# A change to a kernel

A Trainium2 kernel in Tile for eight cores. Each change is traced through the code before it is run; then its result is given, and at the end why.

## The inputs

From the reference program:

~~~python
D_MODEL = 1024
BATCH = 1
SEQ = 1024
DEPTH = 1
CHUNK = 64
Q_BLOCK = 128
A_HEADS = 8
A_HEAD_DIM = D_MODEL // 16
A_WIDTH = A_HEADS * A_HEAD_DIM
POOL_WINDOWS = (2, 4, 8, 16)
POOL_GROUPS = len(POOL_WINDOWS)
POOL_WIDTH = D_MODEL // 4
POOL_GROUP_DIM = POOL_WIDTH // POOL_GROUPS
CONV_WIDTH = D_MODEL // 4
CONV_K = 3
N_BRANCH = 3
MIX_WIDTH = A_WIDTH + POOL_WIDTH + CONV_WIDTH
D_FF = 4 * D_MODEL
RMS_EPS = 1e-6
NEG_INF = -1e30
IN_COLS = 3 * A_WIDTH + A_HEADS + POOL_WIDTH + 3 * CONV_WIDTH + N_BRANCH * D_MODEL
kernel_name = 'hybrid_fox_pool_conv_block'
_drawn_inputs = setup_float32
def setup_float32(seed: int = 0) -> dict:
    key = jax.random.key(0)
    ks = jax.random.split(key, 20)
    def nrm(k, shape, std):
        return jax.random.normal(k, shape, jnp.float32) * std
    d = D_MODEL
    branch_row_scale = jnp.concatenate([
        jnp.full((A_WIDTH,), A_WIDTH ** -0.5, jnp.float32),
        jnp.full((POOL_WIDTH,), POOL_WIDTH ** -0.5, jnp.float32),
        jnp.full((CONV_WIDTH,), CONV_WIDTH ** -0.5, jnp.float32)])
    return {
        'x': nrm(ks[0], (BATCH, SEQ, d), 1.0),
        'c': nrm(ks[1], (BATCH, d), 1.0),
        'w_ada': nrm(ks[2], (DEPTH, d, 6 * d), 0.5 * d ** -0.5),
        'b_ada': nrm(ks[3], (DEPTH, 6 * d), 0.02),
        'g_mix_pre': 1.0 + nrm(ks[4], (DEPTH, d), 0.05),
        'g_mix_post': 1.0 + nrm(ks[5], (DEPTH, d), 0.05),
        'g_ff_pre': 1.0 + nrm(ks[6], (DEPTH, d), 0.05),
        'g_ff_post': 1.0 + nrm(ks[7], (DEPTH, d), 0.05),
        'w_in': nrm(ks[8], (DEPTH, d, IN_COLS), d ** -0.5),
        'b_f': 3.0 + nrm(ks[9], (DEPTH, A_HEADS), 0.1),
        'w_pool': nrm(ks[10], (DEPTH, POOL_GROUPS, POOL_GROUP_DIM, POOL_GROUP_DIM), POOL_GROUP_DIM ** -0.5),
        'pool_scale': 1.0 + nrm(ks[11], (DEPTH, POOL_WIDTH), 0.1),
        'conv_w': nrm(ks[12], (DEPTH, CONV_K, CONV_WIDTH), CONV_K ** -0.5),
        'w_branch': nrm(ks[13], (DEPTH, MIX_WIDTH, d), 1.0) * branch_row_scale[None, :, None],
        'w_out': nrm(ks[14], (DEPTH, d, d), d ** -0.5),
        'w_ff1': nrm(ks[15], (DEPTH, d, D_FF), d ** -0.5),
        'w_ff2': nrm(ks[16], (DEPTH, D_FF, d), D_FF ** -0.5),
    }
def setup_float32(seed=0):
    import zlib
    import numpy as np
    out = dict(_drawn_inputs(seed))
    spreads = {}
    factors = {'g_mix_post': 3.491,
     'g_ff_pre': 3.494,
     'g_ff_post': 4.117,
     'b_f': 64.0,
     'pool_scale': 3.445}
    for name, (base, spread) in spreads.items():
        noise = np.random.default_rng([zlib.crc32(name.encode()), seed]).standard_normal(out[name].shape)
        drawn = base * np.exp(spread * noise) if base else spread * noise
        out[name] = __import__('jax').numpy.asarray(drawn.astype(out[name].dtype))
    for name, factor in factors.items():
        out[name] = (out[name] * factor).astype(out[name].dtype)
    return out
def setup_inputs():
    return {k: jnp.asarray(v).astype(jnp.bfloat16) for k, v in setup_float32(0).items()}
~~~

## The kernel

This version passes the check below. Lines that stand in the diff are not repeated here, as marked.

~~~python
import contextlib
import ml_dtypes
import numpy as np
import concourse.bass as bass
from concourse import mybir
from concourse.replica_groups import get_cc_xor_peer_info
BF = mybir.dt.bfloat16
F32 = mybir.dt.float32
ALU = mybir.AluOpType
ACT = mybir.ActivationFunctionType
ENG = mybir.EngineType
EPS = 1e-6
NEG = -1e30
NAT = 193
def input_shard_spec():
    cores = ("core_a", "core_b", "hbm")
    return {
        "c": (None, cores),
        "w_ada": (None, cores, None),
        "w_ff1": (None, None, "hbm"),
        "w_ff2": (None, "hbm", None),
    }
def _consts():
    bf = ml_dtypes.bfloat16
    i = np.arange(128)
    ident = np.eye(128, dtype=np.float32)
    mask_qk = np.where(i[None, :] > i[:, None], NEG, 0.0)
    mask_kq = mask_qk.T.copy()
    def shift(k):
        return (i[:, None] == i[None, :] - k).astype(np.float32), (i[:, None] == i[None, :] - k + 128).astype(np.float32)
    s1, s1x = shift(1)
    s2, s2x = shift(2)
    cb = np.concatenate([ident, mask_qk, mask_kq, s1, s2, s1x, s2x], axis=1).astype(bf)
    band = np.zeros((8, 128, 4, 128), np.float32)
    for h in range(8):
        w = (2, 4, 8, 16)[h // 2]
        d = i[None, :] - i[:, None]
        main = ((d >= 0) & (d < w)).astype(np.float32)
        cross = ((d + 128 >= 0) & (d + 128 < w)).astype(np.float32)
        band[h, :, 0] = main / w - ident
        band[h, :, 1] = cross / w
        first = main / np.minimum(i[None, :] + 1, w) - ident
        hi = first.astype(bf).astype(np.float32)
        band[h, :, 2] = hi
        band[h, :, 3] = first - hi
    cf = np.concatenate([np.triu(np.ones((128, 128), np.float32)), np.ones((128, 128), np.float32)], axis=1)
    return cb, cf, band.reshape(8, 128, 512).astype(bf)
def kernel(tc, ins, outs):
    nc = tc.nc
    G8 = [list(range(8))]
    cb_np, cf_np, band_np = _consts()
    d_cb = nc.inline_tensor(cb_np, name="c_cb")
    d_cf = nc.inline_tensor(cf_np, name="c_cf")
    d_band = nc.inline_tensor(band_np, name="c_band")
    x_d = ins["x"][0]
    w_in = ins["w_in"][0]
    w_in_v = w_in.rearrange("(t p) c -> p t c", p=128)
    w_ada = ins["w_ada"][0]
    wbr_v = ins["w_branch"][0].rearrange("(t p) c -> p t c", p=128)
    wout_v = ins["w_out"][0].rearrange("(t p) c -> p t c", p=128)
    wf1_v = ins["w_ff1"][0].rearrange("(t p) c -> p t c", p=128)
    wf2_v = ins["w_ff2"][0].rearrange("(t p) c -> p t c", p=128)
    out_d = outs[0][0]
    pe, dve, act, gp = nc.tensor, nc.vector, nc.scalar, nc.gpsimd
    with contextlib.ExitStack() as es:
        es.enter_context(nc.allow_non_contiguous_dma(reason="small parameter loads"))
        es.enter_context(nc.allow_low_precision(reason="bf16 matmul operands"))
        sb = es.enter_context(tc.sbuf_pool(name="sb", bufs=1))
        ps = es.enter_context(tc.psum_pool(name="ps", bufs=1))
        def pa(shape, dt=F32, nm="pa"):
            return ps.tile(shape, dt, name=nm, tag="a", bufs=3)
        def pq1(shape, dt=F32, nm="pq1"):
            return ps.tile(shape, dt, name=nm, tag="q", bufs=1)
        def pb(nm="pb"):
            return ps.tile([128, 1024], F32, name=nm, tag="b", bufs=2)
        free = []
        def exchange(out, in_, **kw):
            r = free.pop(0)
            inc = bc.remote_dma_broadcast_einops(out, in_, remote_sem=r, **kw)
            bc.wait_inc(r, inc, acquire=[out])
        def peer_of(arm, xor):
            p = get_cc_xor_peer_info(arm.logical, xor)
            return dict(pid=p.peer_pid, routing_id=p.peer_routing_id, dma_engine_mask=p.peer_dma_mask)
        def swap(cc, sem, out, in_):
            for arm in tc.SwitchCoreId([ENG.Pool], n=128):
                cc.remote_dma(out, in_, remote_sem=sem, **peer_of(arm, 1))
            cc.wait_inc(sem, 16, acquire=[out])
        ld = nc.sync.dma_start
        es.enter_context(tc.manual_schedule(engines={ENG.PE, ENG.Activation, ENG.DVE, ENG.Pool, ENG.SP}))
# ... lines 90 to 105 stand in the diff
            gp.dma_start(out=vrow[48 + 8 * n : 56 + 8 * n], in_=ins[nm][0].rearrange("(t c) -> t c", c=128))
# ... lines 107 to 119 stand in the diff
        for i in range(5, 8):
            ld(out=xt[:, i], in_=xv[:, i])
        bfb = sb.tile([128, 1], BF, name="bfb")
        ld(out=bfb[:], in_=ins["b_f"][:, bass.ds(pid, 1)].broadcast_to([128, 1]))
        cwr = sb.tile([128, 3, 32], BF, name="cwr")
        ld(out=cwr[:], in_=ins["conv_w"][:, :, bass.ds(pid * 32, 32)].broadcast_to([128, 3, 32]))
        wg = sb.tile([128, 3, 8, 128], BF, name="wg", tag="wg")
        ld(out=wg[:, 1], in_=w_in_v[:, :, bass.ds(pid * 128 + 2568 + 1024, 128)])
        cf = sb.tile([128, 256], F32, name="cf")
        ld(out=cf[:], in_=d_cf[:, :])
        ld(out=cb[:, 1:7].rearrange("p a b -> p (a b)"), in_=d_cb[:, 128:896])
        ld(out=wg[:, 2], in_=w_in_v[:, :, bass.ds(pid * 128 + 2568 + 2048, 128)])
        band = sb.tile([128, 4, 128], BF, name="band")
        ld(out=band[:].rearrange("p a b -> p (a b)"), in_=d_band[bass.ds(pid, 1), :, :].rearrange("o p c -> p (o c)"))
        ld(out=wg[:, 0], in_=w_in_v[:, :, bass.ds(pid * 128 + 2568, 128)])
        wpl = sb.tile([128, 2, 128], BF, name="wpl")
        dve.memset(wpl[:], 0.0)
        for g in range(4):
            q = (g % 2) * 64
            ld(out=wpl[q : q + 64, g // 2, q : q + 64], in_=ins["w_pool"][0, g])
        psc = sb.tile([128, 2], BF, name="psc")
        ld(out=psc[:], in_=ins["pool_scale"][0].rearrange("(b p) -> p b", p=128))
        for i in range(4):
            ld(out=wa2[:, i * 1024 : i * 1024 + 1024], in_=w_ada[:, 2048 + i * 1024 : 3072 + i * 1024])
        xown = sb.tile([128, 1024], BF, name="xown")
        ld(out=xown[:], in_=x_d[bass.ds(pid * 128, 128), :])
        wbr = sb.tile([128, 8, 1024], BF, name="wbr", tag="wbr")
        for t in (4, 5, 6, 7, 0, 1, 2, 3):
            ld(out=wbr[:, t], in_=wbr_v[:, t])
# ... lines 149 to 198 stand in the diff
        gp.memset(QT[64:128], 0.0)
        gp.memset(KT[64:128], 0.0)
        gp.memset(QT[64:67], 1.0)
        gp.memset(KT[96:98], 1.0)
        gp.memset(V[:, :, 64:65], 1.0)
        hT = sb.tile([128, 8, 1024], BF, name="hT", tag="D")
        ss = sb.tile([128, 8], F32, name="ss")
        dg = sb.tile([128, 8, 128], BF, name="dg")
        def stats(i, eng):
            sq = sb.tile([128, 1024], BF, name="sq", tag="sq" if eng is act else "sq2")
            if eng is act:
                act.activation(sq[:], xt[:, i], ACT.Square, accum_out=ss[:, i : i + 1])
            else:
# ... lines 212 to 219 stand in the diff
            dst = hT[:, t, hf * 512 : hf * 512 + 512]
            if eng is act:
                act.activation(dst, p, ACT.Identity, scale=A1[:, t : t + 1], bias=B1[:, t : t + 1])
            else:
# ... lines 224 to 239 stand in the diff
        dve.tensor_tensor(m1[:], m1[:], vT[:, 0:16], ALU.add)
        B1 = m1[:, 0:8]
        dve.scalar_tensor_tensor(A1[:], m1[:, 8:16], 1.0, vT[:, 48:56], ALU.add, ALU.mult)
        for t in range(8):
            modulate(t, 0, pbank[t], act if t % 2 else dve)
        fn = sb.tile([128, 8], F32, name="fn")
# ... lines 246 to 273 stand in the diff
                dve.tensor_copy(cu[:, i2], p[:, :, 97:129])
# ... lines 275 to 297 stand in the diff
        def gate(n, hf):
            p = pa([128, 512], F32, "pg")
# ... lines 300 to 316 stand in the diff
        cum = sb.tile([128, 8], F32, name="cum")
        c3 = sb.tile([128, 8, 3], BF, name="c3")
        dve.tensor_copy(c3[:, :, 0], pcum[:])
        dve.tensor_tensor(cum[:], pcum[:], c3[:, :, 0], ALU.subtract)
# ... lines 321 to 335 stand in the diff
        pcs = sb.tile([128, 8, 2, 32], BF, name="pcs")
        pp = pq1([128, 2, 8, 32], F32, "pp")
        pe.matmul(pp[:, 0, 1:8], lhsT=band[:, 0], rhs=up[:, 1:8], start=True, stop=False)
        pe.matmul(pp[:, 0, 1:8], lhsT=band[:, 1], rhs=up[:, 0:7], start=False, stop=True)
        pe.matmul(pp[:, 0, 0], lhsT=band[:, 2], rhs=up[:, 0], start=True, stop=False)
        pe.matmul(pp[:, 0, 0], lhsT=band[:, 3], rhs=up[:, 0], start=False, stop=True)
        pe.matmul(pp[:, 1], lhsT=ident, rhs=cuk[:, 0], start=True, stop=False)
        for k in (1, 2):
            pe.matmul(pp[:, 1, 1:8], lhsT=cb[:, 4 + k], rhs=cuk[:, k, 0:7], start=False, stop=False)
        for k in (1, 2):
            pe.matmul(pp[:, 1], lhsT=cb[:, 2 + k], rhs=cuk[:, k], start=False, stop=k == 2)
        negm = sb.tile([128, 8], F32, name="negm")
        nm2 = sb.tile([128, 8, 2], BF, name="nm2")
        def s_max(i):
            n = (i + 1) * 128
            p = pa([128, 512], F32, "pS") if i < 4 else pb("pS")
            q = slice(i * 128, i * 128 + 128)
            for c0 in range(0, n, 512):
                c1 = min(n, c0 + 512)
                pe.matmul(p[:, c0:c1], lhsT=QT[0:67, q], rhs=KT[0:67, c0:c1], start=True, stop=c1 != n)
            pe.matmul(p[:, q], lhsT=ident, rhs=mask_qk, start=False, stop=True)
            dve.tensor_reduce(negm[:, i : i + 1], p[:, 0:n], mybir.AxisListType.X, ALU.max, negate=True)
        def m_split(hf):
            sl = slice(hf * 4, hf * 4 + 4)
            dve.tensor_copy(nm2[:, sl, 0], negm[:, sl])
            dve.tensor_tensor(nm2[:, sl, 1], negm[:, sl], nm2[:, sl, 0], ALU.subtract)
        def m_rows(hf):
            p = pq1([128, 512], F32, "pm")
            for i in range(4):
                pe.matmul(p[96:98, i * 128 : (i + 1) * 128], lhsT=nm2[:, hf * 4 + i], rhs=ident, start=True, stop=True)
            act.copy(QT[96:98, hf * 512 : hf * 512 + 512], p[96:98])
        PT = sb.tile([128, 8, 1024], BF, name="PT", tag="E")
        snd = sb.tile([128, 8, 64], BF, name="snd")
        def s_exp(hf, js):
            for j in js:
                k = slice(j * 128, j * 128 + 128)
                c0 = max(j * 128, hf * 512)
                c1 = hf * 512 + 512
                p = pa([128, 512], F32, "pST")
                o = c0 - hf * 512
                diag = c0 == j * 128
                pe.matmul(p[:, o:512], lhsT=KT[0:98, k], rhs=QT[0:98, c0:c1], start=True, stop=not diag)
                if diag:
                    pe.matmul(p[:, o : o + 128], lhsT=ident, rhs=mask_kq, start=False, stop=True)
                act.activation(PT[:, j, c0:c1], p[:, o:512], ACT.Exp)
        def p_v(hf):
            po = pq1([128, 4, 65], F32, "po")
            for i in range(4):
                q = slice((hf * 4 + i) * 128, (hf * 4 + i) * 128 + 128)
                for j in range(hf * 4 + i + 1):
                    pe.matmul(po[:, i], lhsT=PT[:, j, q], rhs=V[:, j], start=j == 0, stop=j == hf * 4 + i)
            rs = sb.tile([128, 4, 1], F32, name="rs", bufs=2)
            dve.reciprocal(rs[:], po[:, :, 64:65])
            dve.tensor_tensor(snd[:, hf * 4 : hf * 4 + 4], po[:, :, 0:64], rs[:].broadcast_to([128, 4, 64]), ALU.mult)
        for i in range(4):
            s_max(i)
        m_split(0)
        act.copy(pcs[:, :, 0], pp[:, 0])
# ... lines 394 to 411 stand in the diff
        A2 = sb.tile([128, 8], F32, name="A2")
        B2 = m2[:, 8:16]
# ... lines 414 to 423 stand in the diff
        wpT = sb.tile([128, 2, 128], BF, name="wpT")
        pw = pa([128, 2, 128], BF, "pwp")
        for b_ in range(2):
# ... lines 427 to 468 stand in the diff
            p = pb("pbr")
            p4 = p[:].rearrange("p (f b r) -> p f b r", f=4, b=2)
            for df in range(4):
                fs = slice((f + df) * 128, (f + df) * 128 + 128)
                for t in range(2):
                    pe.matmul(p4[:, df, 0], lhsT=wb2[:, t, fs], rhs=brT[:, 4 + t], start=t == 0, stop=t == 1)
                for t in range(2):
# ... lines 476 to 487 stand in the diff
                fs = slice((f + df) * 128, (f + df) * 128 + 128)
                for t in range(4):
# ... lines 490 to 518 stand in the diff
        dve.tensor_scalar(dg2[:, 0], ident, r2, None, ALU.mult)
        dve.tensor_scalar(dg2[:, 1], ident, r2, rs_, ALU.mult, ALU.mult)
        h2T = sb.tile([128, 2, 8, 128], BF, name="h2T")
        yrcv = sb.tile([128, 1024], BF, name="yrcv")
        fall = sb.tile([128, 2, 8, 512], BF, name="fall", tag="wbr")
        p2p = es.enter_context(tc.collective(replica_groups=G8, shared_outs=[h2T[:, 1], yrcv[:], fall[:]], sems=6))
        for q in range(2):
            pT = pa([128, 4, 128], F32, "ph2")
            for t in range(4):
                fs = slice((q * 4 + t) * 128, (q * 4 + t) * 128 + 128)
                pe.matmul(pT[:, t], lhsT=xown[:, fs], rhs=dg2[:, 0], start=True, stop=False)
                pe.matmul(pT[:, t], lhsT=yg[:, fs], rhs=dg2[:, 1], start=False, stop=True)
            for t in range(4):
                tt = q * 4 + t
                if q:
                    dve.tensor_scalar(h2T[:, 0, tt], pT[:, t], A2[:, tt : tt + 1], B2[:, tt : tt + 1], ALU.mult, ALU.add)
                else:
                    act.activation(h2T[:, 0, tt], pT[:, t], ACT.Identity, scale=A2[:, tt : tt + 1], bias=B2[:, tt : tt + 1])
        swap(p2p, p2p.sems[0], h2T[:, 1], h2T[:, 0])
        x1 = sb.tile([128, 1024], F32, name="x1", tag="wa1")
        dve.scalar_tensor_tensor(x1[:], yg[:], rs_, xown[:], ALU.mult, ALU.add)
        hid = sb.tile([128, 2, 16, 128], BF, name="hid", tag="wa2")
        for rw in range(2):
            for c4 in range(4):
                p = pa([128, 4, 128], F32, "pf1")
                for c in range(4):
                    ch = (c4 * 4 + c) * 128
                    for t in range(8):
                        pe.matmul(p[:, c], lhsT=wf1[ch // 1024][:, t, ch % 1024 : ch % 1024 + 128], rhs=h2T[:, rw, t], start=t == 0, stop=t == 7)
                rl = sb.tile([128, 4, 128], BF, name="rl", bufs=2)
                act.activation(rl[:], p[:], ACT.Relu)
                dve.tensor_tensor(hid[:, rw, c4 * 4 : c4 * 4 + 4], rl[:], rl[:], ALU.mult)
        def ff2(p, rw, hf, more):
            for c in range(16):
                pe.matmul(p, lhsT=hid[:, rw, c], rhs=wf2[c // 8][:, c % 8, hf * 512 : hf * 512 + 512], start=c == 0, stop=c == 15 and not more)
        ysnd = sb.tile([128, 1024], BF, name="ysnd")
        for hf in range(2):
            p = pa([128, 512], F32, "py2")
            ff2(p[:], 1, hf, False)
            if hf:
                dve.tensor_copy(half(ysnd, hf), p[:])
            else:
                act.copy(half(ysnd, hf), p[:])
        swap(p2p, p2p.sems[1], yrcv[:], ysnd[:])
        s2 = sb.tile([128, 2], F32, name="s2")
        b2 = sb.tile([128, 1], F32, name="b2")
        tmp = sb.tile([128, 2, 512], BF, name="tmp")
        p2 = [pa([128, 512], F32, f"pz{hf}") for hf in range(2)]
        for hf in range(2):
            ff2(p2[hf][:], 0, hf, True)
            pe.matmul(p2[hf][:], lhsT=ident, rhs=half(yrcv, hf), start=False, stop=True)
            j1 = sb.tile([128, 512], BF, name="j1", tag="sq")
            act.activation(j1[:], p2[hf][:], ACT.Square, accum_out=s2[:, hf : hf + 1])
            if hf == 0:
                dve.tensor_scalar(b2[:], s2[:, 0:1], 1.0 / 1024, EPS, ALU.mult, ALU.add)
            dve.tensor_tensor(tmp[:, hf], p2[hf][:], half(gall[:, 1], hf), ALU.mult)
        rsqrt(s2[:, 1:2], s2[:, 1:2], b2[:])
        fin = sb.tile([128, 2, 512], BF, name="fin")
        out_v = out_d.rearrange("(r p) c -> p r c", p=128)
        for hf in range(2):
            dve.scalar_tensor_tensor(fin[:, hf], tmp[:, hf], s2[:, 1:2], half(x1, hf), ALU.mult, ALU.add)
        for arm in tc.SwitchCoreId([ENG.Pool, ENG.SP], n=128):
            rank = arm.logical % 8
            if rank == 0:
                ld(out=out_v[:, 0], in_=fin[:].rearrange("p a b -> p (a b)"))
                for die in range(2):
                    for hf in range(2):
                        rows = slice(1, 4) if die == 0 else slice(4, 8)
                        p2p.wait_inc(p2p.sems[2 + die * 2 + hf], (3 * 16, 4 * 8)[die], acquire=[fall[:, hf, rows]])
                        ld(out=out_v[:, rows, hf * 512 : hf * 512 + 512], in_=fall[:, hf, rows])
            else:
                for hf in range(2):
                    p2p.remote_dma(fall[:, hf, rank], fin[:, hf], remote_sem=p2p.sems[2 + rank // 4 * 2 + hf], **peer_of(arm, rank))
~~~

## The check

Each version is built for the chip and then run in the instruction-level simulator with its race detector on. The run must end, and the outputs must be finite and agree with the reference within bounds. A version can fail by a data race, a semaphore race, a deadlock, NaN or inf, wrong values, a read of memory that it has not written, or a refusal by the build. The simulator fills memory that was never written with NaN and refuses most reads of bytes that still belong to an earlier tile. Tile gives a tile its slot at its first write; tiles of one tag take their slots in the order in which the code first writes them, while other ready work may be reordered; a deadlock over slots is found when the kernel is built.

## Change 1, to the kernel above

~~~diff
--- before.py
+++ after.py
@@ -90,16 +90,17 @@
         act.preload_act_table_set("natural_log_exp_and_others")
         ccol = sb.tile([128, 1], BF, name="ccol")
         ld(out=ccol[:], in_=ins["c"][0].rearrange("(p o) -> p o", o=1))
+        wa1 = sb.tile([128, 2048], BF, name="wa1", tag="wa1")
+        wa2 = sb.tile([128, 4096], BF, name="wa2", tag="wa2")
+        ld(out=wa1[:, 0:1024], in_=w_ada[:, 0:1024])
+        ld(out=wa1[:, 1024:2048], in_=w_ada[:, 1024:2048])
         xt = sb.tile([128, 8, 1024], BF, name="xt", tag="B")
         xv = x_d.rearrange("(t p) c -> p t c", p=128)
         ld(out=xt[:, 0], in_=xv[:, 0])
         ld(out=xt[:, 1], in_=xv[:, 1])
-        wa1 = sb.tile([128, 2048], BF, name="wa1", tag="wa1")
-        wa2 = sb.tile([128, 4096], BF, name="wa2", tag="wa2")
-        ld(out=wa1[:, 0:1024], in_=w_ada[:, 0:1024])
-        ld(out=wa1[:, 1024:2048], in_=w_ada[:, 1024:2048])
         cb = sb.tile([128, 7, 128], BF, name="cb")
         ld(out=cb[:, 0], in_=d_cb[:, 0:128])
+        ident, mask_qk, mask_kq = cb[:, 0], cb[:, 1], cb[:, 2]
         vrow = sb.tile([80, 128], BF, name="vrow")
         gp.dma_start(out=vrow[0:48], in_=ins["b_ada"][0].rearrange("(j c) -> j c", c=128))
         for n, nm in enumerate(("g_mix_pre", "g_mix_post", "g_ff_pre", "g_ff_post")):
@@ -107,13 +108,53 @@
         ld(out=xt[:, 2], in_=xv[:, 2])
         ld(out=xt[:, 3], in_=xv[:, 3])
         pid = nc.sync.partition_id()
+        hold = sb.tile([1, 2, 64], F32, name="hold")
+        m1 = sb.tile([128, 16], F32, name="m1")
+        m1m = sb.tile([128, 16], F32, name="m1m")
+        ev1 = sb.tile([128, 8, 16], F32, name="ev1")
+        ev2 = sb.tile([128, 8, 32], F32, name="ev2")
+        pcr = sb.tile([128, 2, 8, 32], BF, name="pcr")
+        grcv = sb.tile([128, 8, 3, 128], BF, name="grcv")
+        rcv = sb.tile([128, 8, 64], BF, name="rcv")
+        bc_block = tc.collective(replica_groups=G8, shared_outs=[ev1[:], ev2[:], pcr[:], grcv[:], rcv[:]], sems=6)
+        bc = bc_block.__enter__()
+        free += list(bc.sems)
+        ones = sb.tile([128, 128], BF, name="ones")
+        dve.memset(ones[:], 1.0)
+        epsc = sb.tile([128, 2], F32, name="epsc")
+        dve.memset(epsc[:, 0:1], EPS)
+        dve.memset(epsc[:, 1:2], 4.0 * EPS)
+        eps1, eps4 = epsc[:, 0:1], epsc[:, 1:2]
+        wz = sb.tile([128, 512], BF, name="wz")
+        dve.memset(wz[:], 0.0)
+        def warm(n):
+            p = pa([128, 512], F32, "warm")
+            for _ in range(n):
+                pe.matmul(p[:], lhsT=ones[:], rhs=wz[:], start=True, stop=True)
+        def rsqrt(out, in_, bias):
+            act.activation(out, in_, ACT.Ln, scale=1.0 / 1024, bias=bias)
+            act.activation(out, out, ACT.Exp, scale=-0.5)
+        th = sb.tile([128, 1], F32, name="th")
+        act.activation(th[:], ccol[:], ACT.Exp, scale=-1.0)
+        sc = sb.tile([128, 1], BF, name="sc")
+        dve.tensor_scalar(th[:], th[:], 1.0, None, ALU.add)
+        dve.reciprocal(th[:], th[:])
+        dve.tensor_tensor(sc[:], th[:], ccol[:], ALU.mult)
+        def mod_part(w, n, mine, every):
+            p = pq1([128, n], F32, "pmod")
+            for j in range(n):
+                pe.matmul(p[:, j : j + 1], lhsT=w[:, j * 128 : j * 128 + 128], rhs=sc[:], start=True, stop=True)
+            dve.tensor_copy(mine[:], p[:])
+            exchange(every[:], mine[:], repeat="R p f -> S p R f")
+        warm(6)
+        mod_part(wa1, 16, m1m, ev1)
+        ld(out=hold[:, 0, 0:16], in_=m1m[0:1])
         wn = sb.tile([128, 8, NAT], BF, name="wn")
         wqk = sb.tile([128, 8, 128], BF, name="wqk")
         ld(out=wn[:, :, 0:64], in_=w_in_v[:, :, bass.ds(pid * 64 + 1024, 64)])
         ld(out=wn[:, :, 64:65], in_=w_in_v[:, :, bass.ds(pid + 1536, 1)])
         for n in range(4):
             ld(out=wn[:, :, 65 + 32 * n : 97 + 32 * n], in_=w_in_v[:, :, bass.ds(pid * 32 + 1544 + 256 * n, 32)])
-        ident, mask_qk, mask_kq = cb[:, 0], cb[:, 1], cb[:, 2]
         ld(out=xt[:, 4], in_=xv[:, 4])
         ld(out=wqk[:, :, 0:64], in_=w_in_v[:, :, bass.ds(pid * 64, 64)])
         ld(out=wqk[:, :, 64:128], in_=w_in_v[:, :, bass.ds(pid * 64 + 512, 64)])
@@ -149,50 +190,10 @@
         wout = sb.tile([128, 8, 1024], BF, name="wout")
         for t in range(8):
             ld(out=wout[:, t], in_=wout_v[:, t])
-        ev1 = sb.tile([128, 8, 16], F32, name="ev1")
-        ev2 = sb.tile([128, 8, 32], F32, name="ev2")
-        pcr = sb.tile([128, 2, 8, 32], BF, name="pcr")
-        grcv = sb.tile([128, 8, 3, 128], BF, name="grcv")
-        rcv = sb.tile([128, 8, 64], BF, name="rcv")
-        bc_block = tc.collective(replica_groups=G8, shared_outs=[ev1[:], ev2[:], pcr[:], grcv[:], rcv[:]], sems=6)
-        bc = bc_block.__enter__()
-        free += list(bc.sems)
-        ones = sb.tile([128, 128], BF, name="ones")
-        dve.memset(ones[:], 1.0)
-        epsc = sb.tile([128, 2], F32, name="epsc")
-        dve.memset(epsc[:, 0:1], EPS)
-        dve.memset(epsc[:, 1:2], 4.0 * EPS)
-        eps1, eps4 = epsc[:, 0:1], epsc[:, 1:2]
-        wz = sb.tile([128, 512], BF, name="wz")
-        dve.memset(wz[:], 0.0)
-        def warm(n):
-            p = pa([128, 512], F32, "warm")
-            for _ in range(n):
-                pe.matmul(p[:], lhsT=ones[:], rhs=wz[:], start=True, stop=True)
-        def rsqrt(out, in_, bias):
-            act.activation(out, in_, ACT.Ln, scale=1.0 / 1024, bias=bias)
-            act.activation(out, out, ACT.Exp, scale=-0.5)
-        th = sb.tile([128, 1], F32, name="th")
-        act.activation(th[:], ccol[:], ACT.Exp, scale=-1.0)
-        sc = sb.tile([128, 1], BF, name="sc")
-        dve.tensor_scalar(th[:], th[:], 1.0, None, ALU.add)
-        dve.reciprocal(th[:], th[:])
-        dve.tensor_tensor(sc[:], th[:], ccol[:], ALU.mult)
-        def mod_part(w, n, nm, every):
-            mine = sb.tile([128, n], F32, name=nm + "_m")
-            red = sb.tile([128, n], F32, name=nm)
-            p = pq1([128, n], F32, "pmod")
-            for j in range(n):
-                pe.matmul(p[:, j : j + 1], lhsT=w[:, j * 128 : j * 128 + 128], rhs=sc[:], start=True, stop=True)
-            dve.tensor_copy(mine[:], p[:])
-            exchange(every[:], mine[:], repeat="R p f -> S p R f")
-            return red
-        warm(6)
-        m1 = mod_part(wa1, 16, "m1", ev1)
-        warm(8)
         vT = sb.tile([128, 80], F32, name="vT")
         pv = pq1([128, 80], BF, "pv")
         pe.transpose(pv[:], vrow[:], ident[0:80, 0:80])
+        warm(7)
         QT = sb.tile([128, 1024], BF, name="QT", tag="qt")
         KT = sb.tile([128, 1024], BF, name="KT", tag="kt")
         V = sb.tile([128, 8, 65], BF, name="V")
@@ -212,8 +213,7 @@
                 dve.scalar_tensor_tensor(sq[:], xt[:, i], 1.0, xt[:, i], ALU.mult, ALU.mult, accum_out=ss[:, i : i + 1])
         def diag(i, n):
             rsqrt(ss[:, i : i + n], ss[:, i : i + n], eps1)
-            for k in range(i, i + n):
-                dve.tensor_scalar(dg[:, k], ident, ss[:, k : k + 1], None, ALU.mult)
+            dve.tensor_tensor(dg[:, i : i + n], ident.unsqueeze(1).broadcast_to([128, n, 128]), ss[:, i : i + n].unsqueeze(2).broadcast_to([128, n, 128]), ALU.mult)
         def normT(out, i, t):
             pe.matmul(out, lhsT=xt[:, i, t * 128 : t * 128 + 128], rhs=dg[:, i], start=True, stop=True)
         def modulate(t, hf, p, eng):
@@ -224,16 +224,15 @@
                 dve.tensor_scalar(dst, p, A1[:, t : t + 1], B1[:, t : t + 1], ALU.mult, ALU.add)
         stats(0, act)
         stats(1, dve)
-        diag(0, 2)
         dve.tensor_copy(vT[:], pv[:])
         stats(2, act)
         stats(3, dve)
-        diag(2, 2)
+        diag(0, 4)
         bb = [pb("pt0"), pb("pt1")]
         pbank = [bb[0][:, 0:512], bb[0][:, 512:1024], bb[1][:, 0:512], bb[1][:, 512:1024]]
         pbank += [pa([128, 512], F32, "pt")[:] for _ in range(3)] + [pq1([128, 512], F32, "pt")[:]]
-        for i in range(4):
-            for t in range(8):
+        for t in range(8):
+            for i in range(4):
                 normT(pbank[t][:, i * 128 : i * 128 + 128], i, t)
         A1 = sb.tile([128, 8], F32, name="A1")
         dve.tensor_reduce(m1[:], ev1[:].rearrange("p r j -> p j r"), mybir.AxisListType.X, ALU.add)
@@ -246,28 +245,31 @@
         up = sb.tile([128, 8, 32], BF, name="up")
         cu = sb.tile([128, 8, 32], F32, name="cu")
         cgb = sb.tile([128, 8, 32], F32, name="cgb")
-        def z_nat(hf):
+        def z_nat(hf, between=None):
             pn = [pb(f"pn{b}")[:].rearrange("p (i c) -> p i c", i=2) for b in range(2)]
             for t in range(8):
                 for b in range(2):
                     for i in range(2):
                         row = hf * 512 + (b * 2 + i) * 128
                         pe.matmul(pn[b][:, i, 0:NAT], lhsT=hT[:, t, row : row + 128], rhs=wn[:, t], start=t == 0, stop=t == 7)
+                if between:
+                    between(t)
             return pn
-        def z_qk(hf, between=None):
+        def z_qk(hf):
             cols = slice(hf * 512, hf * 512 + 512)
             pq = pq1([128, 512], F32, "pqk")
             for t in range(8):
                 pe.matmul(pq[:], lhsT=wqk[:, t], rhs=hT[:, t, cols], start=t == 0, stop=t == 7)
-                if between:
-                    between(t)
             act.mul(QT[0:64, cols], pq[0:64], 0.125)
             dve.tensor_copy(KT[0:64, cols], pq[64:128])
+        def z_f(hf, pn):
+            for b in range(2):
+                i2 = slice(hf * 4 + b * 2, hf * 4 + b * 2 + 2)
+                dve.tensor_scalar(fn[:, i2].unsqueeze(2), pn[b][:, :, 64:65], bfb[:], None, ALU.add)
         def z_evac(hf, pn):
             for b in range(2):
                 i2 = slice(hf * 4 + b * 2, hf * 4 + b * 2 + 2)
                 p = pn[b]
-                dve.tensor_scalar(fn[:, i2].unsqueeze(2), p[:, :, 64:65], bfb[:], None, ALU.add)
                 act.copy(V[:, i2, 0:64], p[:, :, 0:64])
                 act.copy(cgb[:, i2], p[:, :, 129:161])
                 dve.tensor_copy(up[:, i2], p[:, :, 65:97])
@@ -275,23 +277,37 @@
                 dve.tensor_tensor(cu[:, i2], cu[:, i2], p[:, :, 161:193], ALU.mult)
         for i in range(4, 8):
             stats(i, act if i % 2 else dve)
-            if i % 2:
-                diag(i - 1, 2)
+        diag(4, 4)
         pn = z_nat(0)
-        def between(t):
+        def normT1(t):
+            if t > 7:
+                return
             p = pa([128, 512], F32, "pt")
             for i in range(4, 8):
                 normT(p[:, (i - 4) * 128 : (i - 3) * 128], i, t)
             modulate(t, 1, p[:], act if t % 2 else dve)
+        z_f(0, pn)
         z_evac(0, pn)
-        z_qk(0, between)
+        z_qk(0)
+        normT1(0)
+        normT1(1)
         wf1 = [sb.tile([128, 8, 1024], BF, name=f"wf1_{n}", tag="BH"[n]) for n in range(2)]
         def load_f1(n):
             for t in range(8):
                 ld(out=wf1[n][:, t], in_=wf1_v[:, t, n * 1024 : n * 1024 + 1024])
         load_f1(0)
         load_f1(1)
-        pn = z_nat(1)
+        pn = z_nat(1, lambda t: normT1(t + 2))
+        fa = sb.tile([128, 8], F32, name="fa")
+        sp = sb.tile([128, 16], F32, name="sp")
+        dve.memset(sp[:, 8:9], 0.0)
+        z_f(1, pn)
+        act.activation(fa[:], fn[:], ACT.Abs)
+        act.activation(fa[:], fa[:], ACT.Exp, scale=-1.0)
+        act.activation(fa[:], fa[:], ACT.Ln, bias=1.0)
+        dve.tensor_scalar(fn[:], fn[:], 0.0, None, ALU.min)
+        dve.tensor_tensor(sp[:, 0:8], fa[:], fn[:], ALU.subtract)
+        dve.tensor_tensor_scan(sp[:, 9:16], sp[:, 8:9].broadcast_to([128, 7]), sp[:, 0:7], 0.0, ALU.add, ALU.add)
         z_evac(1, pn)
         z_qk(1)
         gsnd = sb.tile([128, 3, 1024], BF, name="gsnd", tag="s6")
@@ -300,17 +316,6 @@
             for t in range(8):
                 pe.matmul(p[:], lhsT=wg[:, n, t], rhs=hT[:, t, hf * 512 : hf * 512 + 512], start=t == 0, stop=t == 7)
             act.activation(gsnd[:, n, hf * 512 : hf * 512 + 512], p[:], ACT.Tanh, scale=0.5)
-        m2 = mod_part(wa2, 32, "m2", ev2)
-        fa = sb.tile([128, 8], F32, name="fa")
-        sp = sb.tile([128, 16], F32, name="sp")
-        act.activation(fa[:], fn[:], ACT.Abs)
-        act.activation(fa[:], fa[:], ACT.Exp, scale=-1.0)
-        act.activation(fa[:], fa[:], ACT.Ln, bias=1.0)
-        dve.tensor_scalar(fn[:], fn[:], 0.0, None, ALU.min)
-        dve.tensor_tensor(sp[:, 0:8], fa[:], fn[:], ALU.subtract)
-        dve.memset(sp[:, 8:9], 0.0)
-        dve.tensor_tensor_scan(sp[:, 9:16], sp[:, 8:9].broadcast_to([128, 7]), sp[:, 0:7], 0.0, ALU.add, ALU.add)
-        gate(1, 0)
         pcum = pa([128, 8], F32, "pcum")
         pe.matmul(pcum[:], lhsT=cf[:, 0:128], rhs=sp[:, 0:8], start=True, stop=False)
         pe.matmul(pcum[:], lhsT=cf[:, 128:256], rhs=sp[:, 8:16], start=False, stop=True)
@@ -321,15 +326,18 @@
         dve.tensor_copy(c3[:, :, 1], cum[:])
         dve.tensor_tensor(cum[:], cum[:], c3[:, :, 1], ALU.subtract)
         dve.tensor_copy(c3[:, :, 2], cum[:])
-        gate(1, 1)
+        gate(1, 0)
+        m2m = sb.tile([128, 32], F32, name="m2m")
+        mod_part(wa2, 32, m2m, ev2)
         for hf in range(2):
-            prow = pq1([128, 512], F32, "prow")
+            prow = (pa if hf else pq1)([128, 512], F32, "prow")
             for i in range(4):
                 pe.matmul(prow[64:67, i * 128 : (i + 1) * 128], lhsT=c3[:, hf * 4 + i], rhs=ident, start=True, stop=True)
             if hf:
                 act.copy(KT[64:67, 512:1024], prow[64:67])
             else:
                 dve.tensor_copy(KT[64:67, 0:512], prow[64:67])
+        gate(1, 1)
         cuk = sb.tile([128, 3, 8, 32], BF, name="cuk")
         for k in range(3):
             dve.tensor_tensor(cuk[:, k], cu[:], cwr[:, 2 - k : 3 - k].broadcast_to([128, 8, 32]), ALU.mult)
@@ -394,18 +402,13 @@
         dve.tensor_tensor(pcs[:, :, 1], pp[:, 1], cgb[:], ALU.mult)
         exchange(pcr[:], pcs[:], rearrange="R p S b f -> S p b R f")
         gate(2, 0)
+        m_rows(0)
         s_max(4)
-        m_rows(0)
         s_exp(0, range(0, 4))
         s_max(5)
         gate(2, 1)
         exchange(grcv[:, :, 1:3], gsnd[:, 1:3].rearrange("p b (s f) -> p b s f", s=8), rearrange="R p b S f -> S p R b f")
-        s_max(6)
-        p_v(0)
-        s_max(7)
-        m_split(1)
-        gate(0, 0)
-        m_rows(1)
+        m2 = sb.tile([128, 32], F32, name="m2")
         dve.tensor_reduce(m2[:], ev2[:].rearrange("p r j -> p j r"), mybir.AxisListType.X, ALU.add)
         dve.tensor_tensor(m2[:], m2[:], vT[:, 16:48], ALU.add)
         G12 = sb.tile([128, 2, 8], F32, name="G12")
@@ -414,10 +417,18 @@
         dve.tensor_tensor(G12[:, 0], m2[:, 0:8], vT[:, 56:64], ALU.mult)
         dve.scalar_tensor_tensor(A2[:], m2[:, 16:24], 1.0, vT[:, 64:72], ALU.add, ALU.mult)
         dve.tensor_tensor(G12[:, 1], m2[:, 24:32], vT[:, 72:80], ALU.mult)
-        dgs = sb.tile([128, 2, 8, 128], BF, name="dgs", tag="dgs")
+        dgs = sb.tile([128, 2, 8, 128], BF, name="dgs")
         for n in range(2):
             gp.tensor_tensor(dgs[:, n], ident.unsqueeze(1).broadcast_to([128, 8, 128]), G12[:, n].unsqueeze(2).broadcast_to([128, 8, 128]), ALU.mult)
-        gall = sb.tile([128, 2, 1024], BF, name="gall")
+        s_max(6)
+        p_v(0)
+        s_max(7)
+        m_split(1)
+        gate(0, 0)
+        m_rows(1)
+        gate(0, 1)
+        exchange(grcv[:, :, 0:1], gsnd[:, 0:1].rearrange("p b (s f) -> p b s f", s=8), rearrange="R p b S f -> S p R b f")
+        s_exp(1, range(0, 3))
         wb2 = sb.tile([128, 2, 1024], BF, name="wb2")
         pscf = sb.tile([128, 2], F32, name="pscf")
         dve.tensor_copy(pscf[:], psc[:])
@@ -427,42 +438,29 @@
             pe.transpose(pw[:, b_], wpl[:, b_], ident)
         for b_ in range(2):
             dve.tensor_scalar(wpT[:, b_], pw[:, b_], pscf[:, b_ : b_ + 1], None, ALU.mult)
-        s_exp(1, range(0, 3))
-        gate(0, 1)
-        s_exp(1, range(3, 8))
-        exchange(grcv[:, :, 0:1], gsnd[:, 0:1].rearrange("p b (s f) -> p b s f", s=8), rearrange="R p b S f -> S p R b f")
+        s_exp(1, range(3, 6))
         for b_ in range(2):
             p = pb("pwb")
             for hf in range(2):
                 pe.matmul(p[:, hf * 512 : hf * 512 + 512], lhsT=wpT[:, b_], rhs=wbr[:, 4 + b_, hf * 512 : hf * 512 + 512], start=True, stop=True)
             dve.tensor_copy(wb2[:, b_], p[:])
+        s_exp(1, range(6, 8))
+        brT = sb.tile([128, 8, 128], BF, name="brT")
+        pT = pa([128, 4, 128], BF, "pbT")
+        for t in range(2):
+            pe.transpose(pT[:, t], pcr[:, 0, 4 * t : 4 * t + 4].rearrange("p r f -> p (r f)"), ident)
+            pe.transpose(pT[:, 2 + t], pcr[:, 1, 4 * t : 4 * t + 4].rearrange("p r f -> p (r f)"), ident)
+        dve.tensor_copy(brT[:, 4:8], pT[:])
         p_v(1)
         exchange(rcv[:], snd[:], rearrange="R p S f -> S p R f")
-        bc_block.__exit__(None, None, None)
-        wf2 = [sb.tile([128, 8, 1024], BF, name=f"wf2_{n}", tag="DE"[n]) for n in range(2)]
-        gate_ld = sb.tile([1, 64], BF, name="gate_ld")
-        ld(out=gate_ld[:], in_=rcv[0:1, 0])
-        for n in range(2):
-            for t in range(8):
-                ld(out=wf2[n][:, t], in_=wf2_v[:, n * 8 + t])
+        gall = sb.tile([128, 2, 1024], BF, name="gall")
         for n in range(2):
             for hf in range(2):
                 p = pa([128, 512], F32, "pgall")
                 pe.matmul(p[:], lhsT=ones[:], rhs=dgs[:, n, hf * 4 : hf * 4 + 4], start=True, stop=True)
                 act.copy(gall[:, n, hf * 512 : hf * 512 + 512], p[:])
-        xg = sb.tile([128, 1024], BF, name="xg")
-        dve.tensor_tensor(xg[:], xown[:], gall[:, 0], ALU.mult)
-        sx0 = sb.tile([128, 1], F32, name="sx0")
-        junk0 = sb.tile([128, 1024], BF, name="sq", tag="sq")
-        act.activation(junk0[:], xown[:], ACT.Square, accum_out=sx0[:])
         act.preload_act_table_set("natural_log_exp_and_others")
-        brT = sb.tile([128, 8, 128], BF, name="brT", tag="kt")
-        pT = pa([128, 4, 128], BF, "pbT")
-        for t in range(2):
-            pe.transpose(pT[:, t], pcr[:, 0, 4 * t : 4 * t + 4].rearrange("p r f -> p (r f)"), ident)
-            pe.transpose(pT[:, 2 + t], pcr[:, 1, 4 * t : 4 * t + 4].rearrange("p r f -> p (r f)"), ident)
-        act.copy(brT[:, 4:8], pT[:])
-        prod = sb.tile([128, 8, 2, 128], BF, name="prod", tag="s6")
+        prod = sb.tile([128, 8, 2, 128], BF, name="prod")
         mg = sb.tile([128, 8, 128], BF, name="mg")
         m12 = sb.tile([128, 8, 128], BF, name="m12")
         for f in range(0, 8, 4):
@@ -476,12 +474,19 @@
                     pe.matmul(p4[:, df, 1], lhsT=wbr[:, 6 + t, fs], rhs=brT[:, 6 + t], start=t == 0, stop=t == 1)
             dve.scalar_tensor_tensor(prod[:, f : f + 4], grcv[:, f : f + 4, 1:3], 1.0, p4, ALU.add, ALU.mult)
             dve.tensor_tensor(m12[:, f : f + 4], prod[:, f : f + 4, 0], prod[:, f : f + 4, 1], ALU.add)
+        bc_block.__exit__(None, None, None)
+        wf2 = [sb.tile([128, 8, 1024], BF, name=f"wf2_{n}", tag="DE"[n]) for n in range(2)]
+        gate_ld = sb.tile([1, 64], BF, name="gate_ld")
+        ld(out=gate_ld[:], in_=rcv[0:1, 0])
+        for n in range(2):
+            for t in range(8):
+                ld(out=wf2[n][:, t], in_=wf2_v[:, n * 8 + t])
         pT = pa([128, 4, 128], BF, "paT")
         for t in range(4):
             pe.transpose(pT[:, t], rcv[:, 2 * t : 2 * t + 2].rearrange("p r f -> p (r f)"), ident)
         dve.tensor_copy(brT[:, 0:4], pT[:])
         pr0 = sb.tile([128, 8, 128], BF, name="pr0")
-        py = [pa([128, 512], F32, f"py{hf}") for hf in range(2)]
+        py = [pa([128, 512], F32, f"py{k}") for k in range(3)]
         for f in range(0, 8, 4):
             p = pb("pba")[:, 0:512].rearrange("p (f r) -> p f r", f=4)
             for df in range(4):
@@ -490,29 +495,33 @@
                     pe.matmul(p[:, df], lhsT=wbr[:, t, fs], rhs=brT[:, t], start=t == 0, stop=t == 3)
             dve.scalar_tensor_tensor(pr0[:, f : f + 4], grcv[:, f : f + 4, 0], 1.0, p, ALU.add, ALU.mult)
             dve.tensor_tensor(mg[:, f : f + 4], pr0[:, f : f + 4], m12[:, f : f + 4], ALU.add)
-        for hf in range(2):
+        sx0 = sb.tile([128, 1], F32, name="sx0")
+        junk0 = sb.tile([128, 1024], BF, name="sq", tag="sq")
+        act.activation(junk0[:], xown[:], ACT.Square, accum_out=sx0[:])
+        ychunks = ((0, 512), (512, 768), (768, 1024))
+        for p, (c0, c1) in zip(py, ychunks):
             for f in range(8):
-                pe.matmul(py[hf][:], lhsT=mg[:, f], rhs=wout[:, f, hf * 512 : hf * 512 + 512], start=f == 0, stop=f == 7)
+                pe.matmul(p[:, 0 : c1 - c0], lhsT=mg[:, f], rhs=wout[:, f, c0:c1], start=f == 0, stop=f == 7)
         def half(ap, hf):
             return ap[:, hf * 512 : hf * 512 + 512]
         warm(8)
         yg = sb.tile([128, 1024], BF, name="yg")
-        sy = sb.tile([128, 2, 3], F32, name="sy")
-        for hf in range(2):
+        sy = sb.tile([128, 3, 3], F32, name="sy")
+        for k, (c0, c1) in enumerate(ychunks):
+            p = py[k][:, 0 : c1 - c0]
+            dve.tensor_tensor(yg[:, c0:c1], p, gall[:, 0, c0:c1], ALU.mult)
             j1 = sb.tile([128, 512], BF, name="j1", tag="sq")
-            act.activation(j1[:], py[hf][:], ACT.Square, accum_out=sy[:, hf, 0:1])
-            dve.tensor_tensor(half(yg, hf), py[hf][:], half(gall[:, 0], hf), ALU.mult)
+            act.activation(j1[:, 0 : c1 - c0], p, ACT.Square, accum_out=sy[:, 0, k : k + 1])
             j2 = sb.tile([128, 512], BF, name="j2", tag="sq2")
-            dve.scalar_tensor_tensor(j2[:], half(yg, hf), 1.0, half(xown, hf), ALU.mult, ALU.mult, accum_out=sy[:, hf, 2:3])
+            dve.scalar_tensor_tensor(j2[:, 0 : c1 - c0], yg[:, c0:c1], 2.0, xown[:, c0:c1], ALU.mult, ALU.mult, accum_out=sy[:, 2, k : k + 1])
             j3 = sb.tile([128, 512], BF, name="j3", tag="sq")
-            act.activation(j3[:], half(yg, hf), ACT.Square, accum_out=sy[:, hf, 1:2])
+            act.activation(j3[:, 0 : c1 - c0], yg[:, c0:c1], ACT.Square, accum_out=sy[:, 1, k : k + 1])
         sv = sb.tile([128, 8], F32, name="sv")
-        ay, dy, cy, rs_, u, r2 = (sv[:, i : i + 1] for i in range(6))
-        dve.tensor_tensor(ay, sy[:, 0, 0:1], sy[:, 1, 0:1], ALU.add)
-        rsqrt(rs_, ay, eps4)
-        dve.tensor_tensor(dy, sy[:, 0, 1:2], sy[:, 1, 1:2], ALU.add)
-        dve.tensor_scalar(cy, sy[:, 0, 2:3], sy[:, 1, 2:3], 2.0, ALU.add, ALU.mult)
-        dve.tensor_scalar(u, dy, rs_, cy, ALU.mult, ALU.add)
+        s3 = sv[:, 0:3]
+        rs_, u, r2 = (sv[:, i : i + 1] for i in range(3, 6))
+        dve.tensor_reduce(s3, sy[:], mybir.AxisListType.X, ALU.add)
+        rsqrt(rs_, sv[:, 0:1], eps4)
+        dve.tensor_scalar(u, sv[:, 1:2], rs_, sv[:, 2:3], ALU.mult, ALU.add)
         dve.tensor_scalar(u, u, rs_, sx0[:], ALU.mult, ALU.add)
         rsqrt(r2, u, eps1)
         dg2 = sb.tile([128, 2, 128], BF, name="dg2")
~~~

### Trace

1. Hunks in order.
- Loads: `wa1` moves ahead of `xt`; `ident` is bound right after `cb[:, 0]` is loaded.
- Prologue: the `bc` block, `ones`, `wz`, `sc`, `mod_part` and the `ev1` exchange move up. `hold` and the name `m1m` are new, and `m1` is now declared outside `mod_part`; `ld(out=hold[:, 0, 0:16], in_=m1m[0:1])` sits on SP.
- `diag` becomes one broadcast multiply over n tiles; the normT loops are swapped.
- `z_nat` takes the callback, `z_f` is split off, and `normT1` runs inside `z_nat(1)`. `load_f1(0)` (tag B) now precedes most `normT1` calls.
- The forget chain, `pcum`, `gate(1, 0)`, `mod_part(wa2...)` and `prow` (q, then a) are reordered.
- `m_rows(0)`, the m2 chain, `dgs`, `gate(0, 1)`, the `grcv` exchange, `brT`, `gall` and the `bc` exit move. Tags kt, s6 and dgs are dropped for `brT`, `prod`, `dgs`; `xg` goes.
- `py` is three tiles; `sy` is [128,3,3], reduced at once.

2. Can the early prologue stall? SP issues `ccol` and both `wa1` loads before the `hold` load, and `hold` waits only for `dve.tensor_copy(mine[:], p[:])`. That copy needs 16 matmuls over `wa1[:, 0:2048]` and `sc`, which needs only `ccol`. `warm(6)` needs two DVE memsets. Nothing in the chain needs an SP load placed after `hold`. Shapes [1,16] and [1,16] agree, both F32. `m1m` is only read by that DMA and by the remote one. `hold` is never read.

3. Semaphores: `free` has six. Uses are ev1, ev2, pcr, grcv 1:3, grcv 0:1 and rcv, six pops in the same order on each core. Each `exchange` ends in `bc.wait_inc(r, inc, acquire=[out])`. The first consumer of each buffer (`m1` reduce, `m2` reduce, pcr transposes, `prod`, `pr0`, `gate_ld`) stands after its exchange. `bc` exits after the rcv exchange, so no receive is outstanding.

4. Does `pv` have its bytes? `vrow` comes by Pool DMA and `ident` from `cb[:, 0]`, both loaded earlier. Tag q goes pmod, pv, then the pbank[7] tile; `vT` copies pv out before the last is needed. `m1` is first written by its reduce from `ev1`; `mod_part` now writes `m1m`. The names match.

5. `diag(0, 4)`: in0 is `ident` as [128,4,128], in1 is `ss[:, 0:4]` as [128,4,128] with step 0 inside, output `dg[:, 0:4]`. Entry k is ident times ss[k], as before. Both SBUF inputs start at partition 0, so the quadrant condition for a DVE hang in the Trainium skill's VectorE page is not met. stats(0) to stats(3) fill columns 0 to 3 first; `diag(4, 4)` follows stats(7).

6. Swapped normT: t=0, i=0..3 fill columns 0..511 of pbank[0]; t=7 fills the q bank. Each matmul is complete alone, so cleared written-bits lose nothing. Banks: a 3 + q 1 + b 4 = 8.

7. Half 1 of hT: `normT1(0)` and `normT1(1)` run before `z_nat(1)`. At t=0 the matmuls read hT tile 0, then the callback makes tile 2; t=3 makes 5; t=5 makes 7; t=6 and t=7 pass 8 and 9 and return. Each tile is issued two trips ahead. `pn[b][:, i]` occupies one bank per i, so the eight-step groups do not share a bank, and the callback uses tag a.

8. Tag B: `wf1[0]` is written in code before xt's last readers. Is this a cycle? SP stops at the first `wf1[0]` load until xt is released, which needs normT1(7) on PE. That needs `dg`, xt, a tag-a slot freed by `modulate`, and A1/B1. The `wa2`, `wbr`, `wout`, `wg`, `cf` and band loads all precede `load_f1` on SP, so nothing there waits for SP to go on. No later xt access follows a wait on wf1. There is no dependency cycle; the slot simply comes late.

9. Forget chain: `z_f(0)` and `z_f(1)` fill all 8 columns of `fn` before Abs. `sp[:, 8:9]` is zeroed before the scan; sp columns 0..7 are written before it reads 0..6. `pcum` follows, reading 0:8 and 8:16, all written. `c3` feeds `prow`; the tag-a tile for hf=1 is read at partitions 64:67 by ACT, and pmod has been copied out before the q tile for hf=0.

10. Attention: `m_rows(0)` needs `nm2` from `m_split(0)` and slot q from `pp`, whose two readers (`act.copy(pcs...)` and the DVE multiply) precede it. Neither waits on a later PE instruction. `s_exp(0)` reads QT rows 96:98 after that. `s_exp(1)` covers 0..2, 3..5, 6..7, all eight, before `p_v(1)`, and `m_rows(1)` precedes it. gsnd plane 0 has both halves before its exchange; planes 1 and 2 likewise.

11. Pool order: grcv 1:3 exchange, `dgs`, grcv 0 exchange. `dgs` waits for G12 on DVE, which waits for ev2, already acquired. It reads SBUF only. `ones` times `dgs` gives `gall` before `yg` uses it.

12. brT columns 4,5 come from pcr plane 0 and 6,7 from plane 1, as the `wb2` and `wbr[:, 6 + t]` matmuls expect. `wf2` takes D after the last gate read of hT and E after `p_v(1)`. `dgs`, `brT` and `prod` now have their own bytes.

13. Space per partition: six 16384 slots 98304; wa1, wa2 12288; constants and small weights to xown 18144; receive buffers 9728; ones, wz 1280; vT, QT, KT, V about 5456; dg, sq, sq2 6144; up, cu, cgb 2560; gsnd, cuk, pcs, snd 9728; dgs, gall, wb2 12288; wpT, brT, prod, mg, m12, pr0 12800; yg, dg2, h2T, yrcv 8704; rl, ysnd, tmp, fin 8192; hold 512; small tiles about 1440. Sum 207568 against about 208 KiB, so it fits with about 5 KiB.

14. Three `py` tiles fill tag a, and `warm(8)` then needs a fourth. PE waits there for py[0]'s readers: the DVE `yg` multiply and ACT Square. Both need only py[0], `gall` and free scratch tiles; the ACT `junk0` ahead needs only `xown`. Neither waits for PE past warm, so the slot frees. This is again a slot freed by readers later in the code, on other engines.

15. Norm arithmetic: chunks 512+256+256 = 1024. sy rows hold the sum of y², the sum of yg² and 2·sum(yg·x). All nine entries are written before the reduce over X gives [128,3] in `sv[:, 0:3]`. Then u = (s1·rs + s2)·rs + sx0, equal to the former expression with its factor 2 moved. `rs_`, `u`, `r2` are columns 3..5. `ay`, `dy`, `cy` and `xg` have no later reader.

16. No fault was found. The riskiest places are the early `wf1[0]` write on tag B and `warm(8)` on tag a, where a slot is released by later code. They are closed by `normT1(t + 2)` needing no later SP load, and by the `yg` multiply and Square needing only finished matmuls. A pass is forecast; the residual risk is a slot deadlock at build.

Verdict before the run: it passes the check (chance of passing: 84 in 100).

### Result

The version passed the check.

## Why change 1 passed

A near version read memory that it had not written, or went out of bounds:

~~~text
concourse.bass_interp.WorkerFailure: Worker process crashed during simulation: 1 (exit code 1), 2 (exit code 1), 3 (exit code 1), 4 (exit code 1), 5 (exit code 1), 6 (exit code 1), 7 (exit code 1), 8 (exit code 1)
Worker 1 raised RuntimeError: Attempt to read data for sbuf tensor m1m_126 (id: 14) accessed memory that's uninitialized
(The other workers' errors are in this exception's `raised`, and on stderr.)
~~~

From that version to this one (the hunks that bear on the fault; one other is left out):

~~~diff
--- before.py
+++ after.py
@@ -154,41 +191,4 @@
         for t in range(8):
             ld(out=wout[:, t], in_=wout_v[:, t])
-        ev1 = sb.tile([128, 8, 16], F32, name="ev1")
-        ev2 = sb.tile([128, 8, 32], F32, name="ev2")
-        pcr = sb.tile([128, 2, 8, 32], BF, name="pcr")
-        grcv = sb.tile([128, 8, 3, 128], BF, name="grcv")
-        rcv = sb.tile([128, 8, 64], BF, name="rcv")
-        bc_block = tc.collective(replica_groups=G8, shared_outs=[ev1[:], ev2[:], pcr[:], grcv[:], rcv[:]], sems=6)
-        bc = bc_block.__enter__()
-        free += list(bc.sems)
-        ones = sb.tile([128, 128], BF, name="ones")
-        dve.memset(ones[:], 1.0)
-        epsc = sb.tile([128, 2], F32, name="epsc")
-        dve.memset(epsc[:, 0:1], EPS)
-        dve.memset(epsc[:, 1:2], 4.0 * EPS)
-        eps1, eps4 = epsc[:, 0:1], epsc[:, 1:2]
-        wz = sb.tile([128, 512], BF, name="wz")
-        dve.memset(wz[:], 0.0)
-        def warm(n):
-            p = pa([128, 512], F32, "warm")
-            for _ in range(n):
-                pe.matmul(p[:], lhsT=ones[:], rhs=wz[:], start=True, stop=True)
-        def rsqrt(out, in_, bias):
-            act.activation(out, in_, ACT.Ln, scale=1.0 / 1024, bias=bias)
-            act.activation(out, out, ACT.Exp, scale=-0.5)
-        th = sb.tile([128, 1], F32, name="th")
-        act.activation(th[:], ccol[:], ACT.Exp, scale=-1.0)
-        sc = sb.tile([128, 1], BF, name="sc")
-        dve.tensor_scalar(th[:], th[:], 1.0, None, ALU.add)
-        dve.reciprocal(th[:], th[:])
-        dve.tensor_tensor(sc[:], th[:], ccol[:], ALU.mult)
-        def mod_part(w, n, mine, every):
-            p = pq1([128, n], F32, "pmod")
-            for j in range(n):
-                pe.matmul(p[:, j : j + 1], lhsT=w[:, j * 128 : j * 128 + 128], rhs=sc[:], start=True, stop=True)
-            dve.tensor_copy(mine[:], p[:])
-            exchange(every[:], mine[:], repeat="R p f -> S p R f")
-        warm(6)
-        mod_part(wa1, 16, m1m, ev1)
         vT = sb.tile([128, 80], F32, name="vT")
         pv = pq1([128, 80], BF, "pv")
~~~

The place where it could most easily have broken is the new SP load `ld(out=hold[:, 0, 0:16], in_=m1m[0:1])`. It reads `m1m`, a new name that only `dve.tensor_copy(mine[:], p[:])` inside `mod_part` writes.

In this version `mod_part(wa1, 16, m1m, ev1)` stands directly above the load. The copy is therefore traced first, and Tile makes the load wait for it. The copy's own inputs come from above as well: `ccol` and both halves of `wa1` are loaded earlier on SP, and `sc` and `warm` stand in the moved block. SP thus waits for work that needs nothing from its later loads.

The near version left that block after the `wout` loads, while the `hold` load already stood in its early place. A read traced before any writer has no write to depend on. Its run stopped with "sbuf tensor m1m_126 (id: 14) accessed memory that's uninitialized". The lines that differ are this block, moved as a whole, which ties the message to them.

The deciding rule is that a tile which the core's own instructions fill, as `m1m` is, must be written, in code order, before such a load reads it. It comes from the message and from how Tile tracks accesses. `hold` has no reader in the printed lines, so its load shapes order and timing, not values.

The trace in hindsight. Step 2 decided it: `hold` "waits only for `dve.tensor_copy(mine[:], p[:])`", and that copy depends on no later SP load. It closed the near version's fault, though step 16 ranked two slot waits as riskier.

Step 3 is false at "so no receive is outstanding". `bc.wait_inc` only declares the gain. The `rcv` receive may still be in flight at the exit, and the readers of `rcv` (`gate_ld` and the `paT` transposes) are what wait. Step 11's "already acquired" for `ev2` is loose in the same way: the count is only declared by then, and the `m2` reduce is the instruction that waits for it.

The byte sum in step 13 recounts to 207568, leaving about 5,200 below about 212,800.

The pass settles the doubts about slots on tags B and a, and about space, for the build; it settles nothing about a chip, where this was not run.

To carry over. When a change adds an early load that reads a new tile, or moves the block that fills it, check that the writer under that name stands above the read in code order. Check too that the writer needs nothing queued behind that load on the same engine.
